# A change to a kernel

A Trainium2 kernel in Tile. Each change is traced through the code before it is run; then its result is given, and at the end why.

## The inputs

From the reference program:

~~~python
D_MODEL = 1024
BATCH = 1
SEQ = 512
DEPTH = 1
CHUNK = 64
N_META = 16
QBLK = 128
SB_HEADS = 8
SB_HEAD_DIM = D_MODEL // SB_HEADS
DF_HEADS = 8
DF_HEAD_DIM = D_MODEL // (2 * DF_HEADS)
SB_W = SB_HEADS * SB_HEAD_DIM
DF_QK_W = DF_HEADS * 2 * DF_HEAD_DIM
DF_V_W = DF_HEADS * 2 * DF_HEAD_DIM
IN_W = 3 * SB_W + 2 * DF_QK_W + DF_V_W
D_FF = -(-(8 * D_MODEL) // (3 * 256)) * 256
EPS = 1e-6
kernel_name = 'hybrid_stickbreak_diffattn_block'
_drawn_inputs = setup_inputs
def setup_inputs(seed: int = 0) -> dict:
    key = jax.random.key(seed)
    ks = jax.random.split(key, 20)
    f32 = jnp.float32
    nrm = lambda k, shape, scale: (jax.random.normal(k, shape, f32) * scale)
    gain = lambda k, shape: 1.0 + 0.05 * jax.random.normal(k, shape, f32)
    return {
        'x': jax.random.normal(ks[0], (BATCH, SEQ, D_MODEL), f32),
        'meta': nrm(ks[1], (N_META, D_MODEL), 1.0),
        'norm_mix_g': gain(ks[2], (DEPTH, D_MODEL)),
        'w_in': nrm(ks[3], (DEPTH, D_MODEL, IN_W), D_MODEL ** -0.5),
        'w_gate': nrm(ks[4], (DEPTH, D_MODEL, 2 * D_MODEL), D_MODEL ** -0.5),
        'b_gate': nrm(ks[5], (DEPTH, 2 * D_MODEL), 0.1),
        'lam_q1': nrm(ks[6], (DEPTH, DF_HEAD_DIM), 0.1),
        'lam_k1': nrm(ks[7], (DEPTH, DF_HEAD_DIM), 0.1),
        'lam_q2': nrm(ks[8], (DEPTH, DF_HEAD_DIM), 0.1),
        'lam_k2': nrm(ks[9], (DEPTH, DF_HEAD_DIM), 0.1),
        'subln_g': gain(ks[10], (DEPTH, 2 * DF_HEAD_DIM)),
        'w_br_sb': nrm(ks[11], (DEPTH, SB_W, D_MODEL), SB_W ** -0.5),
        'w_br_df': nrm(ks[12], (DEPTH, DF_V_W, D_MODEL), DF_V_W ** -0.5),
        'w_out': nrm(ks[13], (DEPTH, D_MODEL, D_MODEL), D_MODEL ** -0.5),
        'norm_ffn_g': gain(ks[14], (DEPTH, D_MODEL)),
        'w_ffn_gate': nrm(ks[15], (DEPTH, D_MODEL, D_FF), D_MODEL ** -0.5),
        'w_ffn_up': nrm(ks[16], (DEPTH, D_MODEL, D_FF), D_MODEL ** -0.5),
        'w_ffn_down': nrm(ks[17], (DEPTH, D_FF, D_MODEL), D_FF ** -0.5),
        'norm_final_g': gain(ks[18], (D_MODEL,)),
    }
def setup_inputs(seed=0):
    import zlib
    import numpy as np
    out = dict(_drawn_inputs(seed))
    spreads = {}
    factors = {'lam_q1': 172.336, 'lam_k2': 200.0, 'lam_k1': 8.0}
    for name, (base, spread) in spreads.items():
        noise = np.random.default_rng([zlib.crc32(name.encode()), seed]).standard_normal(out[name].shape)
        drawn = base * np.exp(spread * noise) if base else spread * noise
        out[name] = __import__('jax').numpy.asarray(drawn.astype(out[name].dtype))
    for name, factor in factors.items():
        out[name] = (out[name] * factor).astype(out[name].dtype)
    return out
~~~

## The kernel

This version passes the check below. Parts that the changes do not touch are left out, as marked.

~~~python
import math
from contextlib import ExitStack
import concourse.bass as bass
import concourse.tile as tile
from concourse import mybir
from concourse.masks import make_identity
from concourse._compat import with_exitstack
F32 = mybir.dt.float32
F32R = mybir.dt.float32r
BF16 = mybir.dt.bfloat16
AF = mybir.ActivationFunctionType
ALU = mybir.AluOpType
AX = mybir.AxisListType
P = 128
D = 1024
SEQ = 512
NM = 16
L = NM + SEQ
KT = D // P
HL = L // 2
NH = 8
NQ = SEQ // P
DFF = 2816
NFF = DFF // P
EPS = 1e-6
LAM_INIT = 0.8 - 0.6 * math.exp(-0.3 * 0)
SB_SCALE = 128 ** -0.5
DF_SCALE = 0.125
BIG = 1.0e30
EVAC = 150
WARM = 14
STAGE, READY = 5, 3
@with_exitstack
def block_kernel(ctx: ExitStack, tc: tile.TileContext, x, meta, norm_mix_g, w_in, w_gate, b_gate,
                 lam_q1, lam_k1, lam_q2, lam_k2, subln_g, w_br_sb, w_br_df, w_out, norm_ffn_g,
                 w_ffn_gate, w_ffn_up, w_ffn_down, norm_final_g, out):
    nc = tc.nc
    PSUM = bass.MemoryType.PSUM
    w_in, w_gate, w_br_sb, w_br_df, w_out = (w[0].rearrange("(kt p) c -> p kt c", p=P) for w in (w_in, w_gate, w_br_sb, w_br_df, w_out))
    w_fg, w_fu, w_fd = (w[0].rearrange("(kt p) c -> p kt c", p=P) for w in (w_ffn_gate, w_ffn_up, w_ffn_down))
    const = ctx.enter_context(tc.tile_pool(name="const", bufs=1))
    wpool = ctx.enter_context(tc.tile_pool(name="wpool", bufs=4))
    xtp = ctx.enter_context(tc.tile_pool(name="xtp", bufs=1))
    small = ctx.enter_context(tc.tile_pool(name="small", bufs=4))
    ps_z = ctx.enter_context(tc.tile_pool(name="ps_z", bufs=2, space=PSUM))
    ps_mm = ctx.enter_context(tc.tile_pool(name="ps_mm", bufs=2, space=PSUM))
    ps_tr = ctx.enter_context(tc.tile_pool(name="ps_tr", bufs=2, space=PSUM))
    def mm_tile():
        return ps_mm.tile([P, 512], F32, tag="mm", name="mm")
    def tr_tile():
        return ps_tr.tile([P, 512], F32, tag="tr", name="tr")
    def z_tile():
        return ps_z.tile([P, 2, 512], F32, tag="z", name="z")
    def use_table(name):
        tc.keep_in_program_order(nc.scalar.preload_act_table_set(name))
    LN_EXP = "natural_log_exp_and_others"
    use_table(LN_EXP)
    def split(hi, lo, src, lo_eng=None, hi_copy=None):
        (hi_copy or nc.scalar.copy)(hi, src)
        (lo_eng or nc.vector).tensor_tensor(lo, src, hi.bitcast(F32), op=ALU.subtract)
    stream = []
    def cols(key, view, c0):
        stream.append((key, view, c0, P, 0, KT))
    def rows(key, view, c0, k0):
        stream.append((key, view, c0, 512, k0, k0 + 2))
    for h in range(NH):
# ... lines 67 to 87 left out
    for half in range(2):
        for k0 in range(0, KT, 2):
            rows(("out", half, k0), w_out, half * 512, k0)
    for f in range(NFF):
        cols(("fg", f), w_fg, f * P)
        cols(("fu", f), w_fu, f * P)
    for half in range(2):
        for k0 in range(0, NFF, 2):
            rows(("down", half, k0), w_fd, half * 512, k0)
    staged, loaded = [], {}
    def stage(upto):
        for n in range(len(staged), min(len(stream), upto)):
            _, view, c0, cw, k0, k1 = stream[n]
            st = wpool.tile([P, k1 - k0, cw], F32, tag="wst", bufs=3, name="wst")
            staged.append(st)
            for a, b in ((0, 4), (4, 8)) if n < 2 else ((0, k1 - k0),):
                nc.sync.dma_start(st[:, a:b], view[:, k0 + a:k0 + b, c0:c0 + cw])
    def parts(n):
        k, _, _, cw, k0, k1 = stream[n]
        loaded[k] = tuple(wpool.tile([P, k1 - k0, cw], F32R, tag=t, name=t) for t in ("wh", "wl"))
        return loaded[k]
    def weights(key):
        at = next(i for i, c in enumerate(stream) if c[0] == key)
        stage(at + STAGE)
        for n in range(len(loaded), min(len(stream), at + READY)):
            wh, wl = parts(n)
            split(wh, wl, staged[n], nc.gpsimd if n < 3 else None)
        return loaded[key]
    def mm3(ps, pairs, start=True, stop=True):
        n = len(pairs)
        for i, (ah, al, bh, bl) in enumerate(pairs):
            nc.tensor.matmul(ps, lhsT=ah, rhs=bh, start=(start and i == 0), stop=False)
            nc.tensor.matmul(ps, lhsT=ah, rhs=bl, start=False, stop=False)
            nc.tensor.matmul(ps, lhsT=al, rhs=bh, start=False, stop=(stop and i == n - 1))
    def proj(ps, w, act, tok, ks=(0, KT)):
        (wh, wl), (ah, al) = w, act
        mm3(ps, [(wh[:, k], wl[:, k], ah[:, k, tok], al[:, k, tok]) for k in range(*ks)], ks[0] == 0, ks[1] == KT)
    def halves(key, act, tok, evac):
        cell = {}
        def first():
            cell["ps"] = mm_tile()
            proj(cell["ps"], weights(key), act, tok, (0, 4))
        def second():
            proj(cell["ps"], weights(key), act, tok, (4, KT))
            with tc.high_priority(offset=EVAC):
                evac(cell["ps"])
        return [first, second]
    xv = x[0].rearrange("(t p) d -> p t d", p=P)
    xT_h = xtp.tile([P, KT, L], F32R, tag="xT_h", name="xT_h")
    xT_l = xtp.tile([P, KT, L], F32R, tag="xT_l", name="xT_l")
    xT = (xT_h, xT_l)
    y_sb = xtp.tile([P, KT, SEQ], F32, tag="y_sb", name="y_sb")
    mid = ExitStack()
    opool = mid.enter_context(tc.tile_pool(name="opool", bufs=2))
    def gate_tile(br):
        return opool.tile([P, SEQ], F32, tag=f"sg{br}", name="sg")
    start = ExitStack()
    sp = start.enter_context(tc.tile_pool(name="startup", bufs=1))
    xs = sp.tile([P, NQ, D], F32, name="xs")
    xn = opool.tile([P, NQ, D], F32, tag="y_df", name="xn", bufs=1)
    prow = sp.tile([33, P], F32, name="prow")
    mt = sp.tile([NM, D], F32, name="mt")
    lam4 = opool.tile([P, 4, 64], F32, tag="sg0", name="lam4")
    nc.scalar.dma_start(mt, meta)
    nc.scalar.dma_start(prow[0:8], norm_mix_g[0].rearrange("(r c) -> r c", c=P))
    nc.scalar.dma_start(prow[8:16], norm_ffn_g[0].rearrange("(r c) -> r c", c=P))
    nc.scalar.dma_start(prow[16:32], b_gate[0].rearrange("(r c) -> r c", c=P))
    nc.scalar.dma_start(prow[32:33], subln_g)
    for t in range(NQ):
        for a in ((0, 1) if t == NQ - 1 else (0,)):
            b = slice(a * 512, D if t < NQ - 1 else (a + 1) * 512)
            nc.sync.dma_start(xs[:, t, b], xv[:, t, b])
    stage(3)
    for i, v in enumerate((lam_q1, lam_k1, lam_q2, lam_k2)):
        nc.gpsimd.dma_start(lam4[:, i], v.broadcast_to([P, 64]))
    ident = const.tile([P, P], F32, name="ident")
    make_identity(nc, ident)
    mask_b = const.tile([P, 144], BF16, name="mask_b")
    nc.gpsimd.memset(mask_b, 0.0)
    nc.gpsimd.affine_select(out=mask_b, in_=mask_b, pattern=[[-1, 144]], compare_op=ALU.is_gt,
                            fill=-BIG, base=0, channel_multiplier=1)
    dist = const.tile([P, L], F32, name="dist")
    nc.gpsimd.iota(dist, pattern=[[-1, L]], base=16 + 384, channel_multiplier=1, allow_small_or_imprecise_dtypes=True)
    ident_b = const.tile([P, P], BF16, name="ident_b")
    ones_r = const.tile([P, P], F32R, name="ones_r")
    onesf = const.tile([P, P], F32, name="onesf")
    eps_t = const.tile([P, 1], F32, name="eps_t")
    pcol = const.tile([P, 33], F32, name="pcol")
    g_mix, g_ffn, bg = pcol[:, 0:8], pcol[:, 8:16], pcol[:, 16:32]
    def rstd(ss, rows_=P, more=None):
        v = small.tile([P, 1], F32, tag="rs_v", name="rs_v")
        r = small.tile([P, 1], F32, tag="rs_r", name="rs_r")
        u = small.tile([P, 1], F32, tag="rs_u", name="rs_u")
        v, r, u = v[0:rows_], r[0:rows_], u[0:rows_]
        nc.scalar.activation(r, ss, AF.Ln, scale=1.0 / D, bias=eps_t[0:rows_] if more is None else more)
        nc.vector.tensor_scalar(v, ss, 1.0 / D, EPS if more is None else more, op0=ALU.mult, op1=ALU.add)
        nc.scalar.activation(r, r, AF.Exp, scale=-0.5)
        nc.vector.scalar_tensor_tensor(u, r, r, v, op0=ALU.mult, op1=ALU.mult)
        nc.vector.tensor_scalar(u, u, -0.5, 1.5, op0=ALU.mult, op1=ALU.add)
        nc.vector.tensor_tensor(r, r, u, op=ALU.mult)
        return r
    E = mybir.EngineType
    order = ExitStack()
    order.enter_context(tc.manual_schedule(engines={E.PE, E.DVE, E.Activation}))
    warm = sp.tile([P, 512], BF16, name="warm")
    nc.vector.memset(warm, 0.0)
    nc.vector.memset(eps_t, EPS)
    nc.vector.memset(onesf, 1.0 / P)
    nc.vector.tensor_copy(ones_r, onesf)
    nc.vector.tensor_copy(ident_b, ident)
    for _ in range(WARM):
        nc.tensor.matmul(mm_tile(), lhsT=warm[:, 0:P], rhs=warm, start=True, stop=True)
    zt = [z_tile() for _ in range(2)]
    banks = [zt[0][:, 0], zt[0][:, 1], zt[1][:, 0], zt[1][:, 1], tr_tile(), tr_tile()]
    def turn_x(t, ks):
        for k in ks:
            nc.tensor.transpose(banks[k][:, t * P:(t + 1) * P], xn[:, t, k * P:(k + 1) * P], ident)
    def evac_x(k):
        nc.scalar.activation(xT_h[:, k, NM:L], banks[k], AF.Copy, scale=g_mix[:, k:k + 1])
        nc.vector.scalar_tensor_tensor(xT_l[:, k, NM:L], banks[k], g_mix[:, k:k + 1], xT_h[:, k, NM:L].bitcast(F32),
                                       op0=ALU.mult, op1=ALU.subtract)
    def meta_rows():
        sqm = sp.tile([P, D], F32, tag="sqj", name="sqm", bufs=2)
        ssm = small.tile([NM, 1], F32, tag="ssm", name="ssm")
        nc.scalar.activation(sqm[0:NM], mt, AF.Square, accum_out=ssm)
        nc.vector.tensor_scalar(mt, mt, rstd(ssm, NM), None, op0=ALU.mult)
        nc.tensor.transpose(pm[:, 256:289], prow, ident[0:33, 0:33])
        nc.vector.tensor_copy(pcol, pm[:, 256:289])
        for k in range(KT):
            nc.tensor.transpose(pm[:, k * NM:(k + 1) * NM], mt[:, k * P:(k + 1) * P], ident[0:NM, 0:NM])
        mT = sp.tile([P, KT, NM], F32, name="mT")
        nc.vector.tensor_tensor(mT, pm[:, 0:KT * NM].rearrange("p (k c) -> p k c", c=NM),
                                g_mix.unsqueeze(2).broadcast_to([P, KT, NM]), op=ALU.mult)
        split(xT_h[:, :, 0:NM], xT_l[:, :, 0:NM], mT)
    pm = mm_tile()
    w0, w1 = parts(0), parts(1)
    for t in range(NQ):
        sq = sp.tile([P, D], F32, tag="sqj", name="sqj", bufs=2)
        ss = small.tile([P, 1], F32, tag="ss", name="ss")
        if t < NQ - 1:
            nc.scalar.activation(sq, xs[:, t], AF.Square, accum_out=ss)
            r = rstd(ss)
            nc.vector.tensor_scalar(xn[:, t], xs[:, t], r, None, op0=ALU.mult)
        else:
            s2 = small.tile([P, 1], F32, tag="s2", name="s2")
            nc.vector.tensor_tensor_reduce(sq[:, 0:512], xs[:, t, 0:512], xs[:, t, 0:512], scale=1.0, scalar=0.0,
                                           op0=ALU.mult, op1=ALU.add, accum_out=s2)
            nc.vector.tensor_scalar(s2, s2, 1.0 / D, EPS, op0=ALU.mult, op1=ALU.add)
            nc.scalar.activation(sq[:, 512:D], xs[:, t, 512:D], AF.Square, accum_out=ss)
            nc.vector.tensor_copy(w0[0][:, 0:4], staged[0][:, 0:4])
            nc.gpsimd.tensor_tensor(w0[1][:, 0:4], staged[0][:, 0:4], w0[0][:, 0:4].bitcast(F32), op=ALU.subtract)
            r = rstd(ss, P, s2)
            nc.vector.tensor_scalar(xn[:, t, 0:512], xs[:, t, 0:512], r, None, op0=ALU.mult)
            nc.scalar.activation(xn[:, t, 512:D], xs[:, t, 512:D], AF.Copy, scale=r)
        turn_x(t, range(6))
        if t == 0:
            meta_rows()
            banks.append(mm_tile())
        turn_x(t, (6,))
    nc.vector.tensor_copy(w0[0][:, 4:8], staged[0][:, 4:8])
    nc.gpsimd.tensor_tensor(w0[1][:, 4:8], staged[0][:, 4:8], w0[0][:, 4:8].bitcast(F32), op=ALU.subtract)
    for k in range(7):
        evac_x(k)
    nc.scalar.copy(w1[0][:, 0:4], staged[1][:, 0:4])
    nc.gpsimd.tensor_tensor(w1[1][:, 0:4], staged[1][:, 0:4], w1[0][:, 0:4].bitcast(F32), op=ALU.subtract)
    start.close()
    QT = slice(NM, L)
    ALL = slice(0, SEQ)
    y_df = opool.tile([P, KT, SEQ], F32, tag="y_df", name="y_df", bufs=1)
    att = ExitStack()
    ap_ = att.enter_context(tc.tile_pool(name="att", bufs=1))
    def kv_units(key, evac):
        def unit(hf):
            s = slice(hf * HL, (hf + 1) * HL)
            ps = mm_tile()
            proj(ps[:, 0:HL], weights(key), xT, s)
            with tc.high_priority(offset=EVAC):
                evac(ps[:, 0:HL], s)
        return [lambda: unit(0), lambda: unit(1)]
    def v_units(key, d):
        vT = ap_.tile([P, L], F32, tag="vT", bufs=1, name="vT")
        def turn():
            vf = ap_.tile([P, 5, P], F32, tag="vf", bufs=2, name="vf")
            pt, p5 = tr_tile(), tr_tile()
            for j in range(4):
                nc.tensor.transpose(pt[:, j * P:(j + 1) * P], vT[:, j * P:(j + 1) * P], ident)
            nc.scalar.copy(vf[:, 0:4], pt.rearrange("p (j c) -> p j c", c=P))
            nc.tensor.transpose(p5[0:NM, 0:P], vT[:, 4 * P:L], ident)
            nc.scalar.copy(vf[0:NM, 4], p5[0:NM, 0:P])
            vh = ap_.tile([P, 3, P], F32R, tag="vh", bufs=2, name="vh")
            vl = ap_.tile([P, 3, P], F32R, tag="vl", bufs=2, name="vl")
            split(vh, vl, vf[:, 0:3], lo_eng=nc.gpsimd)
            d["v"] = (vf, vh, vl)
        return kv_units(key, lambda ps, s: nc.scalar.copy(vT[:, s], ps)), turn
    def attn_out(blocks, d, lo_rows):
        qn = P - lo_rows
        a_h = ap_.tile([P, 3, 512], F32R, tag="a_h", name="a_h")
        a_l = ap_.tile([P, 3, 512], F32R, tag="a_l", name="a_l")
        a_f = ap_.tile([P, P], F32, tag="a_f", name="a_f")
        a_s = ap_.tile([NM, 4, 64], F32, tag="a_s", name="a_s")
        def turn(js):
            for j in js:
                n = 512 - j * P
                pt = tr_tile()
                for t in range(j, NQ):
                    nc.tensor.transpose(pt[:, (t - j) * P:(t - j + 1) * P], blocks(t, j * P, (j + 1) * P), ident)
                if j < 3:
                    nc.scalar.copy(a_h[:, j, 0:n], pt[:, 0:n])
                    nc.vector.tensor_tensor(a_l[:, j, 0:n], pt[:, 0:n], a_h[:, j, 0:n].bitcast(F32), op=ALU.subtract)
                else:
                    nc.scalar.copy(a_f, pt[:, 0:P])
        def turn_rest():
            turn((2, 3))
            pt = tr_tile()
            for t in range(NQ):
                b = blocks(t, (t + 1) * P, (t + 1) * P + NM)
                nc.tensor.transpose(pt[0:NM, t * qn:(t + 1) * qn], b[lo_rows:P], ident[lo_rows:P, lo_rows:P])
            nc.scalar.copy(a_s[:, :, 0:qn], pt[0:NM, 0:4 * qn].rearrange("p (t q) -> p t q", q=qn))
        def weighted():
            vf, vh, vl = d["v"]
            ps = z_tile()[:, 0]
            for j in range(3):
                n = 512 - j * P
                mm3(ps[:, j * P:512], [(vh[:, j], vl[:, j], a_h[:, j, 0:n], a_l[:, j, 0:n])], j == 0, False)
            nc.tensor.matmul(ps[:, 3 * P:512], lhsT=vf[:, 3], rhs=a_f, start=False, stop=False)
            for t in range(NQ):
                nc.tensor.matmul(ps[:, t * P + lo_rows:(t + 1) * P], lhsT=vf[0:NM, t + 1], rhs=a_s[:, t, 0:qn],
                                 start=False, stop=(t == NQ - 1))
            return ps
        return lambda: turn((0, 1)), turn_rest, weighted
    def sb_units(h):
        d = {}
        qh = ap_.tile([P, SEQ], F32R, tag="qh", bufs=2, name="qh")
        ql = ap_.tile([P, SEQ], F32R, tag="ql", bufs=2, name="ql")
        kh = ap_.tile([P, L], F32R, tag="kh", bufs=2, name="kh")
        kl = ap_.tile([P, L], F32R, tag="kl", bufs=2, name="kl")
        d["q"], d["k"] = (qh, ql), (kh, kl)
        def q_evac(ps):
            nc.scalar.activation(qh, ps, AF.Copy, scale=SB_SCALE)
            nc.vector.scalar_tensor_tensor(ql, ps, SB_SCALE, qh.bitcast(F32), op0=ALU.mult, op1=ALU.subtract)
        def k_evac(ps, s):
            nc.scalar.copy(kh[:, s], ps)
            nc.vector.tensor_tensor(kl[:, s], ps, kh[:, s].bitcast(F32), op=ALU.subtract)
        vu, turn = v_units(("sb", h, 2), d)
        return d, halves(("sb", h, 0), xT, QT, q_evac) + kv_units(("sb", h, 1), k_evac) + vu, turn
    def sb_head(h, d, o_h, o_l):
        qh, ql = d["q"]
        kh, kl = d["k"]
        zA, zB = z_tile(), z_tile()
        def score(o, t, k0, k1, mo, mn):
            q = slice(t * P, (t + 1) * P)
            mm3(o, [(qh[:, q], ql[:, q], kh[:, k0:k1], kl[:, k0:k1])], stop=(mn == 0))
            if mn:
                nc.tensor.matmul(o[:, mo:mo + mn], lhsT=ident_b, rhs=mask_b[:, 0:mn], start=False, stop=True)
        score(zA[:, 0, 0:256], 0, 0, 256, NM, P)
        score(zA[:, 0, 144:416], 1, 0, 272, NM + P, P)
        score(zA[:, 1, 0:416], 2, 0, 416, NM + 2 * P, 144)
        score(zB[:, 0, 0:HL], 3, 0, HL, 0, 0)
        score(zB[:, 1, 0:HL], 3, HL, L, 400 - HL, P)
        res = []
        for z, n in ((zA, 416), (zB, HL)):
            zz = z[:, :, 0:n]
            e = ap_.tile([P, 2, n], F32, tag=("w2" if n == 416 else "w1"), name="e")
            s = ap_.tile([P, 2, n], F32, tag=("w3" if n == 416 else "w0"), name="s")
            nc.scalar.activation(e, zz, AF.Abs)
            nc.scalar.activation(e, e, AF.Exp, scale=-1.0)
            nc.scalar.activation(e, e, AF.Ln, bias=1.0)
            nc.vector.scalar_tensor_tensor(s, zz, 0.0, e, op0=ALU.max, op1=ALU.add)
            sf = s.rearrange("p a b -> p (a b)")
            for a, b in (((0, 144), (144, 416), (416, 832)) if n == 416 else ((0, L),)):
                f = sf[:, a:b][:, ::-1]
                nc.vector.tensor_tensor_scan(f, f, f, 0.0, op0=ALU.add, op1=ALU.bypass)
            nc.vector.tensor_tensor(s, zz, s, op=ALU.subtract)
            nc.scalar.activation(s, s, AF.Exp)
            res.append(sf)
        base = ((0, 0), (0, 144), (0, 416), (1, 0))
        t1, t2, av = attn_out(lambda t, k0, k1: res[base[t][0]][:, base[t][1] + k0:base[t][1] + k1], d, 96)
        yield 3
        t1()
        yield 1
        t2()
        yield 1
        ps = av()
        nc.scalar.copy(o_h, ps)
        nc.vector.tensor_tensor(o_l, ps, o_h.bitcast(F32), op=ALU.subtract)
    def df_units(h):
        d = {}
        hs = (slice(0, 64), slice(64, 128))
        q = [ap_.tile([P, SEQ], F32R, tag=("qh", "ql")[c], bufs=2, name=f"dq{c}") for c in range(2)]
        k = [ap_.tile([P, 2, L], F32R, tag=("kh", "kl")[c], bufs=2, name=f"dk{c}") for c in range(2)]
        d["q"], d["k"] = q, k
        def q_evac(ps):
            for c in range(2):
                a, b = hs[c], hs[1 - c]
                nc.scalar.activation(q[c][a], ps[a], AF.Copy, scale=DF_SCALE)
                nc.vector.scalar_tensor_tensor(q[c][b], ps[a], DF_SCALE, q[c][a].bitcast(F32),
                                               op0=ALU.mult, op1=ALU.subtract)
        def k_evac(ps, s):
            for c in range(2):
                a = hs[c]
                nc.scalar.copy(k[c][a, 0, s], ps[a])
                nc.vector.tensor_tensor(k[c][a, 1, s], ps[a], k[c][a, 0, s].bitcast(F32), op=ALU.subtract)
                if s.stop == L:
                    nc.gpsimd.dma_start(k[c][hs[1 - c]].bitcast(F32), k[c][a].bitcast(F32))
        vu, turn = v_units(("df", h, 2), d)
        return d, halves(("df", h, 0), xT, QT, q_evac) + kv_units(("df", h, 1), k_evac) + vu, turn
    late = []
    def df_head(h, d, o_h, o_l):
        q, k = d["q"], d["k"]
        bias = ap_.tile([P, L], F32, tag="bias", name="bias")
        nc.gpsimd.tensor_scalar(bias, dist, -(2.0 ** -(h + 1)), None, op0=ALU.mult)
        mx = small.tile([P, NQ, 2], F32, tag="mx", name="mx")
        ls = small.tile([P, NQ, 2], F32, tag="ls", name="ls")
        prs = [ap_.tile([P, 2, 144 + t * P], F32, tag=f"w{t}", name="pr") for t in range(NQ)]
        def score(o, t, c, k0, k1):
            qs = slice(t * P, (t + 1) * P)
            nc.tensor.matmul(o, lhsT=q[c][:, qs], rhs=k[c][:, 0, k0:k1], start=True, stop=False)
            nc.tensor.matmul(o, lhsT=q[c][:, qs], rhs=k[c][:, 1, k0:k1], start=False, stop=True)
        def biased(t, c, zz, po, bb):
            nc.vector.tensor_tensor_reduce(po, zz, bb, scale=1.0, scalar=-3.0e38, op0=ALU.add, op1=ALU.max,
                                           accum_out=mx[:, t, c:c + 1])
        def scores(t):
            n = 144 + t * P
            z = z_tile()
            for c in range(2):
                score(z[:, c, 0:max(n, 256)], t, c, 0, max(n, 256))
            for c in range(2):
                biased(t, c, z[:, c, 0:n], prs[t][:, c], bias[:, L - n:L])
            maps(t)
        def scores3(c):
            two = lambda v: v.rearrange("p (a b) -> p a b", a=2)
            z = z_tile()
            for hf in range(2):
                score(z[:, hf, 0:HL], 3, c, hf * HL, (hf + 1) * HL)
            biased(3, c, z[:, :, 0:HL], two(prs[3][:, c]), two(bias))
        def maps(t):
            pr = prs[t]
            nm = small.tile([P, 2], F32, tag="nm", name="nm")
            nc.vector.tensor_scalar(nm, mx[:, t], -1.0, None, op0=ALU.mult)
            for c in range(2):
                nc.scalar.activation(pr[:, c], pr[:, c], AF.Exp, bias=nm[:, c:c + 1], accum_out=ls[:, t, c:c + 1])
            rc = small.tile([P, 2], F32, tag="rc", name="rc")
            nc.vector.reciprocal(rc, ls[:, t])
            nc.vector.tensor_tensor(rc[:, 1:2], rc[:, 1:2], nlam, op=ALU.mult)
            nc.vector.tensor_scalar(pr[:, 0], pr[:, 0], rc[:, 0:1], csc, op0=ALU.mult, op1=ALU.mult)
            nc.vector.scalar_tensor_tensor(pr[:, 0], pr[:, 1], rc[:, 1:2], pr[:, 0], op0=ALU.mult, op1=ALU.add)
# ... lines 434 to 450 left out
        ps = av()
        of = ap_.tile([P, SEQ], F32, tag="of", name="of")
        sq = ap_.tile([P, SEQ], F32, tag="sq", name="sq")
        sqh = ap_.tile([P, SEQ], F32R, tag="a_h", name="sqh")
        sql = ap_.tile([P, SEQ], F32R, tag="a_l", name="sql")
        nc.scalar.copy(of, ps)
        nc.gpsimd.tensor_tensor(sq, of, of, op=ALU.mult)
        split(sqh, sql, sq, lo_eng=nc.gpsimd)
        def norm():
            pv = tr_tile()
            nc.tensor.matmul(pv, lhsT=ones_r, rhs=sql, start=True, stop=False)
            nc.tensor.matmul(pv, lhsT=ones_r, rhs=sqh, start=False, stop=True)
            nc.scalar.activation(sq, pv, AF.Ln, bias=eps_c)
            nc.scalar.activation(sq, sq, AF.Exp, scale=-0.5)
            nc.vector.scalar_tensor_tensor(sq, pv, var_max, sq, op0=ALU.is_le, op1=ALU.mult)
            nc.vector.tensor_tensor(of, of, sq, op=ALU.mult)
            nc.scalar.activation(o_h, of, AF.Copy, scale=g_sub)
            nc.vector.scalar_tensor_tensor(o_l, of, g_sub, o_h.bitcast(F32), op0=ALU.mult, op1=ALU.subtract)
        late.append(norm)
    def y_units(name, y, i, o):
        def unit(fs):
            wh, wl = weights((name, i))
            for f in fs:
                ps = mm_tile()
                cs = slice(f % 4 * P, (f % 4 + 1) * P)
                mm3(ps, [(wh[:, k, cs], wl[:, k, cs], o[0][:, k], o[1][:, k]) for k in range(2)])
                if i < 2:
                    nc.scalar.copy(y[:, f], ps)
                else:
                    nc.vector.tensor_tensor(y[:, f], ps, y[:, f], op=ALU.add)
        f0 = i % 2 * 4
        return [lambda: unit((f0, f0 + 1)), lambda: unit((f0 + 2, f0 + 3))]
    def gate(br, f, dst, func):
        def evac(ps):
            nc.scalar.activation(dst, ps, func, bias=bg[:, br * 8 + f:br * 8 + f + 1])
        return halves(("gate", br, f), xT, QT, evac)
    todo = []
    d, units, turn = sb_units(0)
    units[0]()
    banks.append(z_tile()[:, 0])
    for t in range(NQ):
        turn_x(t, (7,))
    evac_x(7)
    nc.scalar.copy(w1[0][:, 4:8], staged[1][:, 4:8])
    nc.vector.tensor_tensor(w1[1][:, 4:8], staged[1][:, 4:8], w1[0][:, 4:8].bitcast(F32), op=ALU.subtract)
    units[1]()
    nc.scalar.activation(dist, dist, AF.Abs)
    nc.gpsimd.memset(dist[0:64, L - 64:L], BIG)
    g_sub = const.tile([P, 1], F32, name="g_sub")
    nc.vector.tensor_scalar(g_sub, pcol[:, 32:33], 1.0 - LAM_INIT, None, op0=ALU.mult)
    lp = opool.tile([P, 2, 64], F32, tag="sg1", name="lp")
    lv = lam4.rearrange("p (a b) c -> p a b c", b=2)
    nc.vector.tensor_tensor(lp, lv[:, :, 0], lv[:, :, 1], op=ALU.mult)
    ls2 = small.tile([P, 2], F32, tag="ls2", name="ls2")
    nc.vector.tensor_reduce(ls2, lp, axis=AX.X, op=ALU.add)
    nc.scalar.activation(ls2, ls2, AF.Exp)
    nlam = const.tile([P, 1], F32, name="nlam")
    nc.vector.tensor_scalar(nlam, ls2[:, 1:2], ls2[:, 0:1], -LAM_INIT, op0=ALU.subtract, op1=ALU.add)
    csc = const.tile([P, 1], F32, name="csc")
    eps_c = const.tile([P, 1], F32, name="eps_c")
    var_max = const.tile([P, 1], F32, name="var_max")
    nc.scalar.activation(csc, nlam, AF.Abs)
    nc.vector.tensor_scalar(csc, csc, 1.0, None, op0=ALU.max)
    nc.vector.reciprocal(csc, csc)
    nc.vector.tensor_tensor(nlam, nlam, csc, op=ALU.mult)
    nc.vector.tensor_scalar(eps_c, csc, csc, EPS, op0=ALU.mult, op1=ALU.mult)
    nc.vector.tensor_scalar(eps_c, eps_c, 1.0e-37, None, op0=ALU.max)
    nc.vector.tensor_scalar(var_max, csc, 3.4028234e38 / P, csc, op0=ALU.mult, op1=ALU.mult)
    order.close()
    for u in units[2:]:
        u()
    turn()
    sg0 = [gate_tile(br) for br in range(2)]
    for br in range(2):
        name, y, head = (("y_sb", y_sb, sb_head), ("y_df", y_df, df_head))[br]
        for h in range(NH):
            if h % 2 == 0:
                o = [opool.tile([P, 2, SEQ], F32R, tag=t, name=t) for t in ("o_h", "o_l")]
            if h + 1 < NH:
                nd, units, turn = (sb_units, df_units)[br](h + 1)
            elif br == 0:
                nd, units, turn = df_units(0)
            else:
                units, turn = [], None
            more = todo.pop(0) if todo else []
            if turn is None:
                units = more + gate(0, 0, sg0[0], AF.Identity) + gate(1, 0, sg0[1], AF.Identity)
            else:
                units = units + more[0:1] + [turn] + more[1:]
            for n in head(h, d, o[0][:, h % 2], o[1][:, h % 2]):
                for _ in range(min(n, len(units))):
# ... lines 542 to 547 left out
    sg1 = [gate_tile(br) for br in range(2)]
# ... lines 549 to 553 left out
    for units in todo:
# ... lines 555 to 559 left out
    mgp = mid.enter_context(tc.tile_pool(name="mgp", bufs=1))
    mg_h = mgp.tile([P, KT, SEQ], F32R, name="mg_h")
    mg_l = mgp.tile([P, KT, SEQ], F32R, name="mg_l")
# ... lines 563 to 572 left out
    hres = xtp.tile([P, NQ, D], F32, tag="y_sb", name="hres")
    for t in range(NQ):
        nc.gpsimd.dma_start(hres[:, t], xv[:, t])
    ssq = [small.tile([P, 2], F32, tag=f"ssq{t}", bufs=2, name="ssq") for t in range(NQ)]
    def accumulate(pool, name, act, nk, half, tail, done):
        ah, al = act
        zt = [z_tile() for _ in range(2)]
        acc = [zt[t // 2][:, t % 2] for t in range(NQ)]
        cs = slice(half * 512, (half + 1) * 512)
        def step(k, t):
            wh, wl = weights((name, half, k // 2 * 2))
            q = slice(t * P, (t + 1) * P)
            mm3(acc[t], [(ah[:, k, q], al[:, k, q], wh[:, k % 2], wl[:, k % 2])], k == 0, k == nk - 1)
        for k in range(nk - tail):
            for t in range(NQ):
                step(k, t)
        for t in range(NQ):
            for k in range(nk - tail, nk):
                step(k, t)
            nc.vector.tensor_tensor(hres[:, t, cs], hres[:, t, cs], acc[t], op=ALU.add)
            sq = pool.tile([P, 512], F32, tag="sq", bufs=2, name="sq")
            nc.scalar.activation(sq, hres[:, t, cs], AF.Square, accum_out=ssq[t][:, half:half + 1])
            if half == 0:
                s0 = ssq[t][:, 0:1]
                nc.vector.tensor_scalar(s0, s0, 1.0 / D, EPS, op0=ALU.mult, op1=ALU.add)
            done(t)
    hT_h = xtp.tile([P, KT, SEQ], F32R, tag="xT_h", name="hT_h")
    hT_l = xtp.tile([P, KT, SEQ], F32R, tag="xT_l", name="hT_l")
    hT = (hT_h, hT_l)
    with tc.tile_pool(name="outp", bufs=1) as op_:
        hn = op_.tile([P, NQ, D], F32, name="hn")
        def normed(t):
            r = rstd(ssq[t][:, 1:2], P, ssq[t][:, 0:1])
            nc.vector.tensor_scalar(hn[:, t], hres[:, t], r, None, op0=ALU.mult)
        accumulate(op_, "out", (mg_h, mg_l), KT, 0, 0, lambda t: None)
        accumulate(op_, "out", (mg_h, mg_l), KT, 1, 4, normed)
        def turned(tp):
            cs = slice(tp * 256, (tp + 1) * 256)
            for k in range(0, KT, 2):
                pt = tr_tile()
                for i in range(2):
                    for t in range(2):
                        nc.tensor.transpose(pt[:, (2 * i + t) * P:(2 * i + t + 1) * P],
                                            hn[:, 2 * tp + t, (k + i) * P:(k + i + 1) * P], ident)
                for i in range(2):
                    g = g_ffn[:, k + i:k + i + 1]
                    p = pt[:, i * 256:(i + 1) * 256]
                    nc.scalar.activation(hT_h[:, k + i, cs], p, AF.Copy, scale=g)
                    nc.vector.scalar_tensor_tensor(hT_l[:, k + i, cs], p, g, hT_h[:, k + i, cs].bitcast(F32),
                                                   op0=ALU.mult, op1=ALU.subtract)
        turned(0)
        early = [mm_tile(), mm_tile()]
        for ps, key in zip(early, (("fg", 0), ("fu", 0))):
            proj(ps[:, 0:256], weights(key), hT, slice(0, 256))
        turned(1)
        for ps, key in zip(early, (("fg", 0), ("fu", 0))):
# ... lines 629 to 631 left out
    with tc.tile_pool(name="ffn", bufs=1) as fp:
        aT_h = fp.tile([P, NFF, SEQ], F32R, name="aT_h")
        aT_l = fp.tile([P, NFF, SEQ], F32R, name="aT_l")
        gF = fp.tile([P, D], F32, name="gF")
        nc.gpsimd.dma_start(gF, norm_final_g.rearrange("(o d) -> o d", o=1).broadcast_to([P, D]))
        for f in range(NFF):
            if f == 0:
                pg, pu = early
            else:
                pg = mm_tile()
                proj(pg, weights(("fg", f)), hT, ALL)
            sg = fp.tile([P, SEQ], F32, tag="sg", bufs=2, name="sg")
            nc.scalar.activation(sg, pg, AF.Silu)
            if f:
                pu = mm_tile()
                proj(pu, weights(("fu", f)), hT, ALL)
            nc.vector.tensor_tensor(sg, pu, sg, op=ALU.mult)
            split(aT_h[:, f], aT_l[:, f], sg)
        use_table(LN_EXP)
        ov = out[0].rearrange("(t p) d -> p t d", p=P)
        def finish(t):
            r = rstd(ssq[t][:, 1:2], P, ssq[t][:, 0:1])
            for half in range(2):
                cs = slice(half * 512, (half + 1) * 512)
                nc.vector.scalar_tensor_tensor(hres[:, t, cs], hres[:, t, cs], r, gF[:, cs], op0=ALU.mult, op1=ALU.mult)
                (nc.sync, nc.scalar)[half].dma_start(ov[:, t, cs], hres[:, t, cs])
        ssq = [small.tile([P, 2], F32, tag=f"ssq{t}", bufs=2, name="ssq") for t in range(NQ)]
        accumulate(fp, "down", (aT_h, aT_l), NFF, 0, 0, lambda t: None)
        accumulate(fp, "down", (aT_h, aT_l), NFF, 1, 6, finish)
_INS = ['x', 'meta', 'norm_mix_g', 'w_in', 'w_gate', 'b_gate', 'lam_q1', 'lam_k1', 'lam_q2', 'lam_k2', 'subln_g',
        'w_br_sb', 'w_br_df', 'w_out', 'norm_ffn_g', 'w_ffn_gate', 'w_ffn_up', 'w_ffn_down', 'norm_final_g']
_OUTS = [((1, SEQ, D), 'float32')]
def kernel(**inputs):
    import numpy as _np
    import concourse.bacc as _bacc
    import concourse.tile as _tile
    from concourse import mybir as _mybir
    from concourse.bass_utils import run_bass_kernel_spmd as _run
    nc = _bacc.Bacc("TRN2", target_bir_lowering=False, num_devices=1)
    arrays, args = {}, []
    for name in _INS:
        a = _np.ascontiguousarray(inputs[name])
        arrays[f"in_{name}_dram"] = a
        args.append(nc.dram_tensor(f"in_{name}_dram", a.shape, _mybir.dt.from_np(a.dtype), kind="ExternalInput").ap())
    for i, (shape, dtype) in enumerate(_OUTS):
        dt = _mybir.dt.from_np(_np.dtype(dtype))
        args.append(nc.dram_tensor(f"out_{i}_dram", shape, dt, kind="ExternalOutput").ap())
# ... lines 679 to 684 left out
~~~

## The check

Each version is built for the chip and then run in the instruction-level simulator with its race detector on. The run must end, and the outputs must be finite and agree with the reference within bounds. A version can fail by a data race, a semaphore race, a deadlock, NaN or inf, wrong values, a read of memory that it has not written, or a refusal by the build. The simulator fills memory that was never written with NaN and refuses most reads of bytes that still belong to an earlier tile. Tile gives a tile its slot at its first write; tiles of one tag take their slots in the order in which the code first writes them, while other ready work may be reordered; a deadlock over slots is found when the kernel is built. The race detector takes semaphore waits and drains, with what follows from them, as order. Queue order serves between TensorE's matmuls and transposes, except in the row-tile case below; on another engine it does not order a compute instruction's write after an earlier compute instruction's read, whatever the distance. It also counts as data races, when nothing orders them, two engines on one PSUM bank and 32-partition quadrant, reads included; two matmuls from different row tiles of one tiling mode into one bank and quadrant; and two Pool instructions in which different Q7 cores both read or both write the same 16 partitions, the cores being counted from each operand's start partition. A wait on an engine's compute instruction covers its earlier compute instructions. Most reads of SBUF or PSUM bytes last written under another tensor's name are refused, padding included.

## Change 1, to the kernel above

~~~diff
--- before.py
+++ after.py
@@ -122,8 +122,17 @@
     def proj(ps, w, act, tok, ks=(0, KT)):
         (wh, wl), (ah, al) = w, act
         mm3(ps, [(wh[:, k], wl[:, k], ah[:, k, tok], al[:, k, tok]) for k in range(*ks)], ks[0] == 0, ks[1] == KT)
-    def halves(key, act, tok, evac):
+    def halves(key, act, tok, evac, by_token=False):
         cell = {}
+        def piece(hf):
+            if hf == 0:
+                cell["ps"] = mm_tile()
+            cs = slice(hf * 256, (hf + 1) * 256)
+            proj(cell["ps"][:, cs], weights(key), act, slice(tok.start + cs.start, tok.start + cs.stop))
+            if hf:
+                evac(cell["ps"])
+        if by_token:
+            return [lambda: piece(0), lambda: piece(1)]
         def first():
             cell["ps"] = mm_tile()
             proj(cell["ps"], weights(key), act, tok, (0, 4))
@@ -141,119 +150,47 @@
     opool = mid.enter_context(tc.tile_pool(name="opool", bufs=2))
     def gate_tile(br):
         return opool.tile([P, SEQ], F32, tag=f"sg{br}", name="sg")
-    start = ExitStack()
-    sp = start.enter_context(tc.tile_pool(name="startup", bufs=1))
-    xs = sp.tile([P, NQ, D], F32, name="xs")
-    xn = opool.tile([P, NQ, D], F32, tag="y_df", name="xn", bufs=1)
-    prow = sp.tile([33, P], F32, name="prow")
-    mt = sp.tile([NM, D], F32, name="mt")
+    xs = opool.tile([P, NQ, D], F32, tag="y_df", name="xs", bufs=1)
+    prow = opool.tile([33, P], F32, tag="sg1", name="prow")
+    mt = opool.tile([P, P], F32, tag="sg1", name="mt")
     lam4 = opool.tile([P, 4, 64], F32, tag="sg0", name="lam4")
-    nc.scalar.dma_start(mt, meta)
     nc.scalar.dma_start(prow[0:8], norm_mix_g[0].rearrange("(r c) -> r c", c=P))
+    nc.scalar.dma_start(mt, meta.rearrange("m (k c) -> (m k) c", c=P))
+    for t in range(2):
+        for a in range(2):
+            nc.sync.dma_start(xs[:, t, a * 512:(a + 1) * 512], xv[:, t, a * 512:(a + 1) * 512])
+    stage(2)
+    for t in range(2, NQ):
+        nc.sync.dma_start(xs[:, t], xv[:, t])
+    stage(3)
     nc.scalar.dma_start(prow[8:16], norm_ffn_g[0].rearrange("(r c) -> r c", c=P))
     nc.scalar.dma_start(prow[16:32], b_gate[0].rearrange("(r c) -> r c", c=P))
     nc.scalar.dma_start(prow[32:33], subln_g)
-    for t in range(NQ):
-        for a in ((0, 1) if t == NQ - 1 else (0,)):
-            b = slice(a * 512, D if t < NQ - 1 else (a + 1) * 512)
-            nc.sync.dma_start(xs[:, t, b], xv[:, t, b])
-    stage(3)
-    for i, v in enumerate((lam_q1, lam_k1, lam_q2, lam_k2)):
-        nc.gpsimd.dma_start(lam4[:, i], v.broadcast_to([P, 64]))
     ident = const.tile([P, P], F32, name="ident")
     make_identity(nc, ident)
     mask_b = const.tile([P, 144], BF16, name="mask_b")
-    nc.gpsimd.memset(mask_b, 0.0)
-    nc.gpsimd.affine_select(out=mask_b, in_=mask_b, pattern=[[-1, 144]], compare_op=ALU.is_gt,
-                            fill=-BIG, base=0, channel_multiplier=1)
     dist = const.tile([P, L], F32, name="dist")
-    nc.gpsimd.iota(dist, pattern=[[-1, L]], base=16 + 384, channel_multiplier=1, allow_small_or_imprecise_dtypes=True)
     ident_b = const.tile([P, P], BF16, name="ident_b")
     ones_r = const.tile([P, P], F32R, name="ones_r")
     onesf = const.tile([P, P], F32, name="onesf")
     eps_t = const.tile([P, 1], F32, name="eps_t")
     pcol = const.tile([P, 33], F32, name="pcol")
     g_mix, g_ffn, bg = pcol[:, 0:8], pcol[:, 8:16], pcol[:, 16:32]
-    def rstd(ss, rows_=P, more=None):
-        v = small.tile([P, 1], F32, tag="rs_v", name="rs_v")
-        r = small.tile([P, 1], F32, tag="rs_r", name="rs_r")
-        u = small.tile([P, 1], F32, tag="rs_u", name="rs_u")
-        v, r, u = v[0:rows_], r[0:rows_], u[0:rows_]
-        nc.scalar.activation(r, ss, AF.Ln, scale=1.0 / D, bias=eps_t[0:rows_] if more is None else more)
-        nc.vector.tensor_scalar(v, ss, 1.0 / D, EPS if more is None else more, op0=ALU.mult, op1=ALU.add)
+    def rstd(ss, n=1, scale=1.0 / D, more=None):
+        v, r, u = (small.tile([P, n], F32, tag=f"rs_{c}{n}", name="rs", bufs=2) for c in "vru")
+        nc.scalar.activation(r, ss, AF.Ln, scale=scale, bias=eps_t if more is None else more)
+        nc.vector.tensor_scalar(v, ss, scale, EPS if more is None else more, op0=ALU.mult, op1=ALU.add)
         nc.scalar.activation(r, r, AF.Exp, scale=-0.5)
-        nc.vector.scalar_tensor_tensor(u, r, r, v, op0=ALU.mult, op1=ALU.mult)
+        if n == 1:
+            nc.vector.scalar_tensor_tensor(u, r, r, v, op0=ALU.mult, op1=ALU.mult)
+        else:
+            nc.vector.tensor_tensor(u, r, r, op=ALU.mult)
+            nc.vector.tensor_tensor(u, u, v, op=ALU.mult)
         nc.vector.tensor_scalar(u, u, -0.5, 1.5, op0=ALU.mult, op1=ALU.add)
         nc.vector.tensor_tensor(r, r, u, op=ALU.mult)
         return r
-    E = mybir.EngineType
-    order = ExitStack()
-    order.enter_context(tc.manual_schedule(engines={E.PE, E.DVE, E.Activation}))
-    warm = sp.tile([P, 512], BF16, name="warm")
-    nc.vector.memset(warm, 0.0)
-    nc.vector.memset(eps_t, EPS)
-    nc.vector.memset(onesf, 1.0 / P)
-    nc.vector.tensor_copy(ones_r, onesf)
-    nc.vector.tensor_copy(ident_b, ident)
-    for _ in range(WARM):
-        nc.tensor.matmul(mm_tile(), lhsT=warm[:, 0:P], rhs=warm, start=True, stop=True)
-    zt = [z_tile() for _ in range(2)]
-    banks = [zt[0][:, 0], zt[0][:, 1], zt[1][:, 0], zt[1][:, 1], tr_tile(), tr_tile()]
-    def turn_x(t, ks):
-        for k in ks:
-            nc.tensor.transpose(banks[k][:, t * P:(t + 1) * P], xn[:, t, k * P:(k + 1) * P], ident)
-    def evac_x(k):
-        nc.scalar.activation(xT_h[:, k, NM:L], banks[k], AF.Copy, scale=g_mix[:, k:k + 1])
-        nc.vector.scalar_tensor_tensor(xT_l[:, k, NM:L], banks[k], g_mix[:, k:k + 1], xT_h[:, k, NM:L].bitcast(F32),
-                                       op0=ALU.mult, op1=ALU.subtract)
-    def meta_rows():
-        sqm = sp.tile([P, D], F32, tag="sqj", name="sqm", bufs=2)
-        ssm = small.tile([NM, 1], F32, tag="ssm", name="ssm")
-        nc.scalar.activation(sqm[0:NM], mt, AF.Square, accum_out=ssm)
-        nc.vector.tensor_scalar(mt, mt, rstd(ssm, NM), None, op0=ALU.mult)
-        nc.tensor.transpose(pm[:, 256:289], prow, ident[0:33, 0:33])
-        nc.vector.tensor_copy(pcol, pm[:, 256:289])
-        for k in range(KT):
-            nc.tensor.transpose(pm[:, k * NM:(k + 1) * NM], mt[:, k * P:(k + 1) * P], ident[0:NM, 0:NM])
-        mT = sp.tile([P, KT, NM], F32, name="mT")
-        nc.vector.tensor_tensor(mT, pm[:, 0:KT * NM].rearrange("p (k c) -> p k c", c=NM),
-                                g_mix.unsqueeze(2).broadcast_to([P, KT, NM]), op=ALU.mult)
-        split(xT_h[:, :, 0:NM], xT_l[:, :, 0:NM], mT)
-    pm = mm_tile()
-    w0, w1 = parts(0), parts(1)
-    for t in range(NQ):
-        sq = sp.tile([P, D], F32, tag="sqj", name="sqj", bufs=2)
-        ss = small.tile([P, 1], F32, tag="ss", name="ss")
-        if t < NQ - 1:
-            nc.scalar.activation(sq, xs[:, t], AF.Square, accum_out=ss)
-            r = rstd(ss)
-            nc.vector.tensor_scalar(xn[:, t], xs[:, t], r, None, op0=ALU.mult)
-        else:
-            s2 = small.tile([P, 1], F32, tag="s2", name="s2")
-            nc.vector.tensor_tensor_reduce(sq[:, 0:512], xs[:, t, 0:512], xs[:, t, 0:512], scale=1.0, scalar=0.0,
-                                           op0=ALU.mult, op1=ALU.add, accum_out=s2)
-            nc.vector.tensor_scalar(s2, s2, 1.0 / D, EPS, op0=ALU.mult, op1=ALU.add)
-            nc.scalar.activation(sq[:, 512:D], xs[:, t, 512:D], AF.Square, accum_out=ss)
-            nc.vector.tensor_copy(w0[0][:, 0:4], staged[0][:, 0:4])
-            nc.gpsimd.tensor_tensor(w0[1][:, 0:4], staged[0][:, 0:4], w0[0][:, 0:4].bitcast(F32), op=ALU.subtract)
-            r = rstd(ss, P, s2)
-            nc.vector.tensor_scalar(xn[:, t, 0:512], xs[:, t, 0:512], r, None, op0=ALU.mult)
-            nc.scalar.activation(xn[:, t, 512:D], xs[:, t, 512:D], AF.Copy, scale=r)
-        turn_x(t, range(6))
-        if t == 0:
-            meta_rows()
-            banks.append(mm_tile())
-        turn_x(t, (6,))
-    nc.vector.tensor_copy(w0[0][:, 4:8], staged[0][:, 4:8])
-    nc.gpsimd.tensor_tensor(w0[1][:, 4:8], staged[0][:, 4:8], w0[0][:, 4:8].bitcast(F32), op=ALU.subtract)
-    for k in range(7):
-        evac_x(k)
-    nc.scalar.copy(w1[0][:, 0:4], staged[1][:, 0:4])
-    nc.gpsimd.tensor_tensor(w1[1][:, 0:4], staged[1][:, 0:4], w1[0][:, 0:4].bitcast(F32), op=ALU.subtract)
-    start.close()
     QT = slice(NM, L)
     ALL = slice(0, SEQ)
-    y_df = opool.tile([P, KT, SEQ], F32, tag="y_df", name="y_df", bufs=1)
     att = ExitStack()
     ap_ = att.enter_context(tc.tile_pool(name="att", bufs=1))
     def kv_units(key, evac):
@@ -329,7 +266,7 @@
             nc.scalar.copy(kh[:, s], ps)
             nc.vector.tensor_tensor(kl[:, s], ps, kh[:, s].bitcast(F32), op=ALU.subtract)
         vu, turn = v_units(("sb", h, 2), d)
-        return d, halves(("sb", h, 0), xT, QT, q_evac) + kv_units(("sb", h, 1), k_evac) + vu, turn
+        return d, halves(("sb", h, 0), xT, QT, q_evac, h == 0) + kv_units(("sb", h, 1), k_evac) + vu, turn
     def sb_head(h, d, o_h, o_l):
         qh, ql = d["q"]
         kh, kl = d["k"]
@@ -484,16 +421,97 @@
         def evac(ps):
             nc.scalar.activation(dst, ps, func, bias=bg[:, br * 8 + f:br * 8 + f + 1])
         return halves(("gate", br, f), xT, QT, evac)
-    todo = []
+    E = mybir.EngineType
+    order = ExitStack()
+    order.enter_context(tc.manual_schedule(engines={E.PE, E.DVE, E.Activation}))
+    warm = opool.tile([P, 512], BF16, tag="o_l", name="warm")
+    nc.vector.memset(warm, 0.0)
+    nc.vector.memset(eps_t, EPS)
+    nc.vector.memset(onesf, 1.0 / P)
+    for _ in range(WARM):
+        nc.tensor.matmul(mm_tile(), lhsT=warm[:, 0:P], rhs=warm, start=True, stop=True)
+    junk = opool.tile([P, 2, 512], F32, tag="o_l", name="junk")
+    diag = opool.tile([P, NQ, P], F32, tag="o_h", name="diag")
+    def scale_x(t):
+        s1, s2 = (small.tile([P, 1], F32, tag=f"ss{i}", name="ss", bufs=2) for i in range(2))
+        nc.scalar.activation(junk[:, 0], xs[:, t, 0:512], AF.Square, accum_out=s1)
+        nc.vector.tensor_tensor_reduce(junk[:, 1], xs[:, t, 512:D], xs[:, t, 512:D], scale=1.0, scalar=0.0,
+                                       op0=ALU.mult, op1=ALU.add, accum_out=s2)
+        nc.vector.tensor_scalar(s2, s2, 1.0 / D, EPS, op0=ALU.mult, op1=ALU.add)
+        nc.vector.tensor_scalar(diag[:, t], ident, rstd(s1, more=s2), None, op0=ALU.mult)
+    def turn_x(bank, t, ks):
+        for k in ks:
+            nc.tensor.matmul(bank[:, k % 2 * 256 + t % 2 * P:k % 2 * 256 + (t % 2 + 1) * P],
+                             lhsT=xs[:, t, k * P:(k + 1) * P], rhs=diag[:, t], start=True, stop=True)
+    def evac_x(bank, half, k):
+        cs = slice(NM + half * 256, NM + (half + 1) * 256)
+        p = bank[:, k % 2 * 256:(k % 2 + 1) * 256]
+        nc.scalar.activation(xT_h[:, k, cs], p, AF.Copy, scale=g_mix[:, k:k + 1])
+        nc.vector.scalar_tensor_tensor(xT_l[:, k, cs], p, g_mix[:, k:k + 1], xT_h[:, k, cs].bitcast(F32),
+                                       op0=ALU.mult, op1=ALU.subtract)
+    pm = mm_tile()
+    w0, w1, w2 = parts(0), parts(1), parts(2)
+    def split_part(n, hi, lo, a, b):
+        wh, wl = loaded[stream[n][0]]
+        hi(wh[:, a:b], staged[n][:, a:b])
+        lo(wl[:, a:b], staged[n][:, a:b], wh[:, a:b].bitcast(F32), op=ALU.subtract)
+    scale_x(0)
+    z = z_tile()
+    tb = [z[:, 0], z[:, 1], tr_tile(), tr_tile()]
+    nc.tensor.transpose(pm[:, 0:P], mt, ident)
+    sqm = opool.tile([P, P], F32, tag="o_h", name="sqm")
+    nc.scalar.activation(sqm, pm[:, 0:P], AF.Square)
+    for j in range(4):
+        turn_x(tb[j], 0, (2 * j, 2 * j + 1))
+    scale_x(1)
+    nc.tensor.matmul(pm[:, 128:256], lhsT=onesf, rhs=sqm, start=True, stop=True)
+    nc.tensor.transpose(pm[:, 256:264], prow[0:8], ident[0:8, 0:8])
+    nc.vector.tensor_copy(g_mix, pm[:, 256:264])
+    split_part(0, nc.vector.tensor_copy, nc.gpsimd.tensor_tensor, 0, 4)
+    split_part(0, nc.vector.tensor_copy, nc.gpsimd.tensor_tensor, 4, 8)
     d, units, turn = sb_units(0)
+    for j in range(4):
+        turn_x(tb[j], 1, (2 * j, 2 * j + 1))
+        for k in (2 * j, 2 * j + 1):
+            evac_x(tb[j], 0, k)
     units[0]()
-    banks.append(z_tile()[:, 0])
-    for t in range(NQ):
-        turn_x(t, (7,))
-    evac_x(7)
-    nc.scalar.copy(w1[0][:, 4:8], staged[1][:, 4:8])
-    nc.vector.tensor_tensor(w1[1][:, 4:8], staged[1][:, 4:8], w1[0][:, 4:8].bitcast(F32), op=ALU.subtract)
+    ssm = small.tile([P, NM], F32, tag="rs_r16", name="ssm", bufs=2)
+    nc.vector.tensor_reduce(ssm, pm[:, 128:256].rearrange("p (m k) -> p m k", k=KT), axis=AX.X, op=ALU.add)
+    rm = rstd(ssm, NM, 1.0 * P / D)
+    gm = opool.tile([P, NM, KT], F32, tag="o_h", name="gm")
+    nc.vector.tensor_tensor(gm, pm[:, 0:P].rearrange("p (m k) -> p m k", k=KT),
+                            rm.unsqueeze(2).broadcast_to([P, NM, KT]), op=ALU.mult)
+    nc.vector.tensor_tensor(gm, gm, g_mix.unsqueeze(1).broadcast_to([P, NM, KT]), op=ALU.mult)
+    gk = gm.rearrange("p m k -> p k m")
+    split(xT_h[:, :, 0:NM], xT_l[:, :, 0:NM], gk)
+    split_part(1, nc.scalar.copy, nc.gpsimd.tensor_tensor, 0, 4)
+    split_part(1, nc.scalar.copy, nc.gpsimd.tensor_tensor, 4, 8)
+    z = z_tile()
+    tb = [z[:, 0], z[:, 1], tr_tile(), tr_tile()]
+    scale_x(2)
+    units[2]()
+    for j in range(4):
+        turn_x(tb[j], 2, (2 * j, 2 * j + 1))
+    split_part(2, nc.scalar.copy, nc.gpsimd.tensor_tensor, 0, 8)
+    scale_x(3)
+    units[4]()
+    for j in range(4):
+        turn_x(tb[j], 3, (2 * j, 2 * j + 1))
+        for k in (2 * j, 2 * j + 1):
+            evac_x(tb[j], 1, k)
     units[1]()
+    units[3]()
+    pm = mm_tile()
+    nc.tensor.transpose(pm[:, 0:33], prow, ident[0:33, 0:33])
+    nc.vector.tensor_copy(pcol[:, 8:33], pm[:, 8:33])
+    for i, v in enumerate((lam_q1, lam_k1, lam_q2, lam_k2)):
+        nc.gpsimd.dma_start(lam4[:, i], v.broadcast_to([P, 64]))
+    nc.gpsimd.memset(mask_b, 0.0)
+    nc.gpsimd.affine_select(out=mask_b, in_=mask_b, pattern=[[-1, 144]], compare_op=ALU.is_gt,
+                            fill=-BIG, base=0, channel_multiplier=1)
+    nc.gpsimd.iota(dist, pattern=[[-1, L]], base=16 + 384, channel_multiplier=1, allow_small_or_imprecise_dtypes=True)
+    nc.vector.tensor_copy(ones_r, onesf)
+    nc.vector.tensor_copy(ident_b, ident)
     nc.scalar.activation(dist, dist, AF.Abs)
     nc.gpsimd.memset(dist[0:64, L - 64:L], BIG)
     g_sub = const.tile([P, 1], F32, name="g_sub")
@@ -517,9 +535,10 @@
     nc.vector.tensor_scalar(eps_c, eps_c, 1.0e-37, None, op0=ALU.max)
     nc.vector.tensor_scalar(var_max, csc, 3.4028234e38 / P, csc, op0=ALU.mult, op1=ALU.mult)
     order.close()
-    for u in units[2:]:
-        u()
+    y_df = opool.tile([P, KT, SEQ], F32, tag="y_df", name="y_df", bufs=1)
+    units[5]()
     turn()
+    todo = []
     sg0 = [gate_tile(br) for br in range(2)]
     for br in range(2):
         name, y, head = (("y_sb", y_sb, sb_head), ("y_df", y_df, df_head))[br]
@@ -602,7 +621,7 @@
     with tc.tile_pool(name="outp", bufs=1) as op_:
         hn = op_.tile([P, NQ, D], F32, name="hn")
         def normed(t):
-            r = rstd(ssq[t][:, 1:2], P, ssq[t][:, 0:1])
+            r = rstd(ssq[t][:, 1:2], more=ssq[t][:, 0:1])
             nc.vector.tensor_scalar(hn[:, t], hres[:, t], r, None, op0=ALU.mult)
         accumulate(op_, "out", (mg_h, mg_l), KT, 0, 0, lambda t: None)
         accumulate(op_, "out", (mg_h, mg_l), KT, 1, 4, normed)
@@ -650,7 +669,7 @@
         use_table(LN_EXP)
         ov = out[0].rearrange("(t p) d -> p t d", p=P)
         def finish(t):
-            r = rstd(ssq[t][:, 1:2], P, ssq[t][:, 0:1])
+            r = rstd(ssq[t][:, 1:2], more=ssq[t][:, 0:1])
             for half in range(2):
                 cs = slice(half * 512, (half + 1) * 512)
                 nc.vector.scalar_tensor_tensor(hres[:, t, cs], hres[:, t, cs], r, gF[:, cs], op0=ALU.mult, op1=ALU.mult)
~~~

### Trace

1. The diff, in order.
 - `halves` gains `by_token`: `piece(0)` and `piece(1)` project 256 tokens each into one `mm` bank. The evacuation comes in `piece(1)`.
 - The `startup` pool goes. `xs` takes tag `y_df`, `prow` and `mt` take `sg1`, and `mt` becomes [128,128]. The DMAs are reordered.
 - `lam4` loads, mask, `iota`, `ones_r` and `ident_b` move later.
 - `rstd` gets a width `n`, with tags `rs_v/r/u` plus n and bufs=2.
 - `sb_units(0)` uses `by_token`.
 - The start sequence is rewritten: `diag`, `sqm` and `gm` on `o_h`, `warm` and `junk` on `o_l`, `pm` on `mm`, `tb` on `z`/`tr`, and `w2 = parts(2)`. Units run in the order 0, 2, 4, 1, 3, then 5.
 - `y_df` is created after `order.close()`. The two later `rstd` callers follow the new signature.

2. Meta layout. `mt` row m*8+k holds chunk k of meta row m, so after the transpose column m*8+k of `pm` holds its 128 features by partition. `onesf` is 1/128, so the matmul gives per-chunk means of squares. The sum over k times `1.0 * P / D` equals the sum of squares over 1024. `gm` is indexed [p,m,k], and `gk` turns it to [p,k,m], which matches `xT_h[:, :, 0:NM]`. The arithmetic closes.

3. Scaled transposes. `turn_x` computes xs-chunk transposed times `diag[:, t]`, which gives columns scaled by rstd. Bank j holds k=2j at columns 0..255 and k=2j+1 at 256..511, with t%2 choosing 128 columns. For j=3, k=7, t=1 the columns are 384..511, inside the bank. Each matmul has `start=True` and no later accumulation, so the bits cleared over the bank (the Trainium skill's PSUM page says bits, not data) do no harm.

4. Token ranges. `units[0]` reads xT columns 16..271, written by `evac_x(...,0,k)` as 16..271. `units[2]` reads 0..263, which needs the meta columns from `split(..., gk)`, printed before it. `units[4]` likewise reads 0..263. `units[1]` reads 272..527, written by `evac_x(...,1,k)`, after `units[4]`. `units[3]` reads 264..527. All writers precede their readers.

5. Does `piece(1)` with start lose the data of `piece(0)`? Its first matmul clears the bank's bits, but the first group is complete and its columns 0..255 are not written again. The data stay. This closes.

6. PSUM slots of `mm`, two in number. The new `pm` holds one and the `ps` of `units[0]` the other until `units[1]`. `units[2]` needs one: `pm` is last read in building `gm`, printed before. `units[4]` then takes the slot freed by the evacuation in `units[2]`. `units[3]` follows `units[1]`. No cycle among these.

7. `o_h` slots, two. `diag` holds one until t=3. `sqm` holds the other until its matmul, and `gm` follows into that one, as slots come from the free pool. `o_l` holds `warm` and `junk`. The `z`/`tr` slots: the first `tb` takes one `z` and both `tr`. The second needs both `tr` released by `evac_x(...,0,k)`, printed before `units[0]`. These close.

8. Weight slots: do the unit order and the prefetch fit? `parts` takes tags `wh` and `wl` from `wpool`, with `bufs=4`. The stream's definition is left out, but the splits before each unit fit the order ("sb",0,0), ("sb",0,1), ("sb",0,2) at indices 0, 1, 2. In the start code `parts(0)`, `parts(1)`, `parts(2)` make three `wh`/`wl` pairs.
 - `units[0]`: `weights` at 0 loops `range(3, 3)`, nothing. `stage(5)` queues staged[3] and staged[4] behind the reads of staged[0] and staged[1]. Both reads come independently of later units.
 - `units[2]`: at 1, `range(3, 4)`, so n=3 makes the fourth `wh`/`wl` pair. All four slots are full once `split_part(2, ...)`, printed before `units[4]`, has first written pair 2.
 - `units[4]`: at 2, `range(4, 5)`, so n=4 makes a fifth pair and issues `split(wh, wl, staged[4], None)`: a `nc.scalar.copy` into `wh`, then a subtraction on Vector. That copy is the tile's first write and needs a freed slot.

9. Which slot can be free at that copy? Pair 0 is read by `units[0]` and again by `units[1]` (`proj(cell["ps"][:, cs], weights(key), ...)`), printed after `units[4]`. Pair 1 is read by `units[2]` and `units[3]`, the latter also after. Pair 2 is read by `units[4]` and `units[5]`. Pair 3 belongs to a later unit still. Every one of the four has a reader after the copy, so none is released by then.

10. Could the copy simply be delayed past `units[1]`? `order.enter_context(tc.manual_schedule(engines={E.PE, E.DVE, E.Activation}))` is open until `order.close()`, which keeps those three engines in the written order. After the copy, Activation has the rest of the printed list: the square and `rstd` of `scale_x(3)`, and `evac_x(tb[j], 1, k)`. `units[1]` on TensorE needs the `xT_h` and `xT_l` columns 272..527 that those evacuations write. So the copy waits for pair 0's release, the release waits for the matmuls of `units[1]`, those wait for `evac_x(...,1,k)`, and these stand behind the copy on Activation. The cycle is closed.

11. Is the same shape present in the old code? There the units ran 0, 1, 2, 3, 4, 5. When n=4 was split at `units[4]`, both readers of pair 0 (`units[0]` and `units[1]`) were already issued, so its slot came free. The new order moves the last reader of pair 0 behind the fifth allocation. That explains why `bufs=4` sufficed and no longer does.

12. Remaining places. `lam4` and the mask are written before their first uses. `pcol[:, 8:33]` is filled by the second transpose of `prow`, before `g_sub`. `lp` on `sg1` waits for `prow` or `mt`, both read earlier. `y_df` waits for `xs`, read last at t=3. No other fault appears.

13. Weighing: one fault, the wait cycle over the `wh` slots, follows from the written order under the manual schedule and holds on every run. A deadlock over slots is met at the build, ahead of any value or race. The forecast is a deadlock; the one reservation is the left-out stream lines, whose order is inferred from the splits.

Verdict before the run: it deadlocks (chance of passing: 5 in 100).

### Result

The version deadlocked.

~~~text
DeadlockException: Deadlock detected!
Tile wh_373 (needed by I-375, InstTensorCopy from kernel.py::59) is waiting for a slot of tag 'wh' (without tag= or offset=, a tile's tag is its name) of pool 'wpool' (bufs=4); all of that tag's slots are held by wh_158, wh_160, wh_162, wh_315.
Tile wst_611 (needed by I-612, InstDMACopy from kernel.py::104) is waiting for a slot of tag 'wst' (without tag= or offset=, a tile's tag is its name) of pool 'wpool' (bufs=3); all of that tag's slots are held by wst_247, wst_313, wst_371.
If the tiles on a line above must be live at the same time, raise bufs= for their tag or give some of them another tag.
  line 698, in kernel: with _tile.TileContext(nc) as tc:
~~~

## Trying a fix

Steps 8 to 10 found it: wh_373 is the fifth pair, split at `units[4]`, and wh_158, wh_160, wh_162 and wh_315 are the four pairs with later readers. wst_611 waits behind it. The repair must postpone that split beyond `units[1]`.

~~~diff
--- before.py
+++ after.py
@@ -110,5 +110,5 @@
         at = next(i for i, c in enumerate(stream) if c[0] == key)
         stage(at + STAGE)
-        for n in range(len(loaded), min(len(stream), at + READY)):
+        for n in range(len(loaded), min(len(stream), at + READY - (at == 2))):
             wh, wl = parts(n)
             split(wh, wl, staged[n], nc.gpsimd if n < 3 else None)
~~~

At index 2 the loop becomes `range(4, 4)`, so `units[4]` needs no fifth slot and Activation reaches `evac_x(...,1,k)`. The fifth and sixth pairs come at index 3, after every reader of pairs 0 and 1 is issued. A DMA for staged[7] then waits for the split printed just behind it, on another engine. A fifth buffer would cost 8 KiB per partition in an SBUF that looks nearly full. A fault hidden by the deadlock remains the main risk. Chance of passing: 82 in 100.

The patched version passed the check.

The run confirms that holding back the fifth pair at index 2 breaks the cycle; the patched version was not run on a chip. It cures the fault and gives up that early split, at `units[5]` too, where pair 0's slot could already serve. "The repair must postpone that split" is too strong: a fifth buffer of both tags would also break this cycle, if it fitted. That the SBUF is nearly full was not tested.

## Why change 1 failed

A slot frees only after its tile's last access, here its last reader. When all slots of a tag are held, a first write in the fixed order of `tc.manual_schedule` deadlocks if no holder can be freed without work that must wait for that write. The rule comes from the code's order and the message. Before change 1 the fifth allocation, in `units[4]()`, came after `units[1]()` and also after `order.close()`, outside the manual schedule.

On a chip. The build stops while the instructions are being ordered, so no program exists and nothing reaches a chip.

The trace in hindsight. The forecast of a deadlock was right; steps 8 and 9 decided it.

Step 10 is false in part: "After the copy, Activation has the rest of the printed list: the square and `rstd` of `scale_x(3)`". `scale_x(3)` is printed before `units[4]()`, hence before the copy. Between the copy and `units[1]()` Activation has the evacuation of `units[4]()` and the `evac_x(tb[j], 1, k)` calls, and the latter close the cycle.

Step 8 rested on the left-out stream lines for indices 0 to 2; the message, with one `wh` tile, wh_315, named between wh_162 and wh_373, fits that order, and the pass of the patched version shows that the fifth pair was made at index 2.

To carry over. When units are reordered under a manual schedule, list at each call of a helper that also prefetches which tiles of the tag still have a later reader, and compare that count with `bufs`. Where the count reaches `bufs`, check that the remaining readers of at least one holder need nothing that must wait for the new tile's first write.
